# A change to a kernel

A Trainium2 kernel in Tile. Each change is traced through the code before it is run; then its result is given, and at the end why.

## The inputs

From the reference program:

~~~python
D_MODEL = 1024
BATCH = 1
SEQ = 2048
DEPTH = 2
GRID_W = 64
CHUNK = 128
Q_BLOCK = 128
D_A = D_MODEL // 2
H_A = 8
HD_A = D_A // H_A
D_B = D_MODEL // 2
HEAD_DIM = 64
H_B = D_B // HEAD_DIM
KV_HEADS = 2
Q_PER_KV = H_B // KV_HEADS
D_KV = KV_HEADS * HEAD_DIM
ROPE_AXIS_DIM = HEAD_DIM // 2
ROPE_THETA = 10000.0
EPS = 1e-6
SPLITS = (D_A, D_A, D_A, D_B, D_KV, D_KV, D_B)
D_IN = sum(SPLITS)
D_MIX = D_A + D_B
kernel_name = "hybrid_gmlp_axial_gqa_encoder"
_drawn_inputs = setup_inputs
def setup_inputs(seed: int = 0) -> dict:
    key = jax.random.key(seed)
    ks = jax.random.split(key, 12)
    f32 = jnp.float32
    x = jax.random.normal(ks[0], (BATCH, SEQ, D_MODEL), f32)
    w_in = jax.random.normal(ks[1], (DEPTH, D_MODEL, D_IN), f32) * D_MODEL ** -0.5
    w_out = jax.random.normal(ks[2], (DEPTH, D_MIX, D_MODEL), f32) * D_MIX ** -0.5
    pre_g = 1.0 + 0.05 * jax.random.normal(ks[3], (DEPTH, D_MODEL), f32)
    post_g = 1.0 + 0.05 * jax.random.normal(ks[4], (DEPTH, D_MODEL), f32)
    ln_a_g = 1.0 + 0.05 * jax.random.normal(ks[5], (DEPTH, D_A), f32)
    ln_a_b = 0.02 * jax.random.normal(ks[6], (DEPTH, D_A), f32)
    spatial_w = jax.random.normal(ks[7], (DEPTH, H_A, CHUNK, CHUNK), f32) * CHUNK ** -0.5
    spatial_b = 1.0 + 0.05 * jax.random.normal(ks[8], (DEPTH, H_A, CHUNK), f32)
    q_norm_g = 1.0 + 0.05 * jax.random.normal(ks[9], (DEPTH, HEAD_DIM), f32)
    k_norm_g = 1.0 + 0.05 * jax.random.normal(ks[10], (DEPTH, HEAD_DIM), f32)
    return {"x": x, "w_in": w_in, "w_out": w_out, "pre_g": pre_g, "post_g": post_g,
            "ln_a_g": ln_a_g, "ln_a_b": ln_a_b, "spatial_w": spatial_w, "spatial_b": spatial_b,
            "q_norm_g": q_norm_g, "k_norm_g": k_norm_g}
def setup_inputs(seed=0):
    import zlib
    import numpy as np
    out = dict(_drawn_inputs(seed))
    spreads = {}
    factors = {'ln_a_b': 3.579, 'q_norm_g': 8.0, 'k_norm_g': 8.0}
    for name, (base, spread) in spreads.items():
        noise = np.random.default_rng([zlib.crc32(name.encode()), seed]).standard_normal(out[name].shape)
        drawn = base * np.exp(spread * noise) if base else spread * noise
        out[name] = __import__('jax').numpy.asarray(drawn.astype(out[name].dtype))
    for name, factor in factors.items():
        out[name] = (out[name] * factor).astype(out[name].dtype)
    return out
~~~

## The kernel

This version passes the check below. Parts that the changes do not touch are left out, as marked.

~~~python
from contextlib import ExitStack
import concourse.bass as bass
import concourse.tile as tile
from concourse import bass_utils, mybir
from concourse.bass import ds, ts
from concourse.masks import make_identity
from concourse._compat import with_exitstack
F32 = mybir.dt.float32
F32R = mybir.dt.float32r
F16 = mybir.dt.float16
I32 = mybir.dt.int32
AF = mybir.ActivationFunctionType
# ... lines 13 to 15 left out
DRAM = bass.MemoryType.DRAM
P = 128
D = 1024
ND = D // P
GRP = 512
TPG = GRP // P
NH = 8
HD = 64
NKV = 2
EPS = 1e-6
WB = 256
C_U, C_VA, C_GA, C_Q, C_K, C_GB = 0, 512, 1024, 1536, 2048, 2304
RSQRT_MAGIC = float(0x5F3759DF)
# ... lines 29 to 31 left out
NORM_SCALE = -8192.0 / D ** 0.5
@with_exitstack
def encoder(ctx: ExitStack, tc, x, w_in, w_out, pre_g, post_g, ln_a_g, ln_a_b,
            spatial_w, spatial_b, q_norm_g, k_norm_g, rope, out):
    nc = tc.nc
    S = x.shape[1]
# ... lines 38 to 43 stand in the diff
    wp = ctx.enter_context(tc.tile_pool(name="wp", bufs=5))
    fp = ctx.enter_context(tc.tile_pool(name="fp", bufs=12))
    rowp = ctx.enter_context(tc.tile_pool(name="rowp", bufs=5))
    lay = ctx.enter_context(tc.tile_pool(name="lay", bufs=1))
    small = ctx.enter_context(tc.tile_pool(name="small", bufs=2))
    psum = ctx.enter_context(tc.tile_pool(name="psum", bufs=1, space=PSUM))
    dram = ctx.enter_context(tc.tile_pool(name="dram", bufs=1, space=DRAM))
# ... lines 51 to 53 left out
        return wp.tile(shape, dt, name=name, tag="w")
    def f_t(name, n=GRP, dt=F32):
        return fp.tile([P, n], dt, name=name, tag="f")
    def row_t(name, shape=(P, D), dt=F32):
        return rowp.tile(list(shape), dt, name=name, tag="row")
    def ps_t(name):
        return psum.tile([P, GRP], F32, name=name, tag="ps", bufs=8)
# ... lines 61 to 65 left out
            def f(*args, **kw):
                return tc.keep_in_program_order(call(*args, **kw))
            return f
    PE, ACT, DVE, POOL = Pinned(nc.tensor), Pinned(nc.scalar), Pinned(nc.vector), Pinned(nc.gpsimd)
    ident = const.tile([P, P], F32, name="ident")
    make_identity(nc, ident)
    ones1 = const.tile([1, P], F32, name="ones1")
    nc.vector.memset(ones1, 1.0)
    two = const.tile([P, 32], F32, name="two")
    nc.vector.memset(two, 2.0)
    ws_d = dram.tile([P, 2, NH * P], F32, name="ws_d")
    xn_d = [[dram.tile([P, D], F32, name=f"xn_{l}_{t}") for t in range(NT)] for l in range(DEPTH - 1)]
    q_d = [dram.tile([NH, 2, HD, GRP], F32, name=f"q_d{g}") for g in range(NG)]
# ... lines 79 to 84 stand in the diff
        return x[0, t * P:(t + 1) * P, :] if l == 0 else xn_d[l - 1][t]
    def x_dst(l, t):
        return out[0, t * P:(t + 1) * P, :] if l == DEPTH - 1 else xn_d[l][t]
    def rsqrt_steps(ms, n, tag, v):
        y = small.tile([P, n], F32, name="rs_y", tag=f"rs_y{tag}")
        t = small.tile([P, n], F32, name="rs_t", tag=f"rs_t{tag}")
        steps = [lambda: v.tensor_scalar(y.bitcast(I32), ms.bitcast(I32), -0.5, RSQRT_MAGIC, ALU.mult, ALU.add)]
        for _ in range(3):
            steps += [lambda: v.tensor_tensor(t, y, y, ALU.mult),
                      lambda: v.scalar_tensor_tensor(t, t, -0.5, ms, ALU.mult, ALU.mult),
                      lambda: v.scalar_tensor_tensor(y, t, 1.5, y, ALU.add, ALU.mult)]
        return y, steps
    def rsqrt_row_steps(ss, z, tag, v):
        m = small.tile([P, 1], F32, name="rs_m", tag=f"rs_m{tag}")
        t = small.tile([P, 1], F32, name="rs_t", tag=f"rs_t{tag}")
        steps = [lambda: v.tensor_scalar(m, ss[:, 0:1], ss[:, 1:2], D * EPS, ALU.add, ALU.add),
                 lambda: v.tensor_scalar(z.bitcast(I32), m.bitcast(I32), -0.5, RSQRT_MAGIC, ALU.mult, ALU.add)]
        for c in (-3.0, -12.0, -768.0):
            steps += [lambda: v.scalar_tensor_tensor(t, z, z, m, ALU.mult, ALU.mult),
                      lambda c=c: v.scalar_tensor_tensor(z, t, c, z, ALU.add, ALU.mult)]
        return steps
    def rsqrt(ms, n, tag):
        y, steps = rsqrt_steps(ms, n, tag, nc.vector)
        for f in steps:
# ... lines 109 to 112 left out
    class Background:
        def __init__(self):
            self.now = 0
            self.jobs = []
        def add(self, delay, f):
            self.jobs.append((self.now + delay, f))
            self.jobs.sort(key=lambda j: j[0])
        def tick(self):
            self.now += 1
            for _ in range(2):
                if self.jobs and self.jobs[0][0] <= self.now:
                    self.jobs.pop(0)[1]()
        def flush(self):
            while self.jobs:
                self.jobs.pop(0)[1]()
    bg = Background()
    PASSES = ((0, 0), (0, 1), (1, 0))
# ... lines 130 to 135 stand in the diff
            nc.sync.dma_start(self.g_pre, pre_g[self.l].rearrange("(t p) -> p t", p=P))
            self.w_kv = self.split_w(raw)
        def gains(self):
            l = self.l
            self.two = lay.tile([P, 32], F32, name="two_v")
            self.gain_q = lay.tile([P, 2, HD], F32, name="gain_q")
            self.gain_k = lay.tile([P, 2, HD], F32, name="gain_k")
            for gain, src in ((self.gain_k, k_norm_g), (self.gain_q, q_norm_g)):
                nc.sync.dma_start(gain[:, 0, :], src[l].partition_broadcast(P))
                gv = gain[:, 1, :].rearrange("p (a h i) -> p a h i", a=2, h=2)
                sv = src[l].rearrange("(a h i) -> a h i", a=2, h=2)
                for h in range(2):
                    nc.sync.dma_start(gv[:, :, h, :], sv[:, 1 - h, :].partition_broadcast(P))
            nc.vector.tensor_scalar_mul(self.gain_q, self.gain_q, HD ** -0.5)
        def spatial_weights(self):
            l = self.l
            self.lng = lay.tile([P, 4], F32, name="lng")
            nc.sync.dma_start(self.lng, ln_a_g[l].rearrange("(t p) -> p t", p=P))
            self.zbias = lay.tile([P, 4, P], F32, name="zbias")
            wsT = row_t("wsT")
            for hf in range(2):
                raw = f_t("fa")
                nc.sync.dma_start(raw.rearrange("p (g j) -> p g j", g=4),
                                  spatial_w[l, 4 * hf:4 * hf + 4].rearrange("g i j -> i g j"))
                hi = f_t("fh", dt=F32R)
                lo = f_t("fl", dt=F32R)
                def t(hf=hf, raw=raw, hi=hi, lo=lo):
                    ps = ps_t("pt")
                    for g in range(4):
                        PE.transpose(ps[:, g * P:(g + 1) * P], raw[:, g * P:(g + 1) * P], ident)
                    sl = slice(hf * GRP, (hf + 1) * GRP)
                    nc.vector.tensor_copy(wsT[:, sl], ps)
                    nc.scalar.copy(hi, wsT[:, sl])
                    nc.gpsimd.tensor_tensor(lo, wsT[:, sl], hi.bitcast(F32), ALU.subtract)
                    nc.sync.dma_start(ws_d[:, 0, sl], hi.bitcast(F32))
                    nc.sync.dma_start(ws_d[:, 1, sl], lo.bitcast(F32))
                bg.add(8 + 4 * hf, t)
            lnb = f_t("fb")
            nc.sync.dma_start(lnb, ln_a_b[l].partition_broadcast(P))
            sb = row_t("sb_row", (1, D))
            nc.sync.dma_start(sb, spatial_b[l:l + 1].rearrange("o g i -> o (g i)"))
            for c in range(4):
                def b(c=c):
                    ps = ps_t("pt")
                    PE.matmul(ps[:, 0:2 * P], lnb[:, c * P:(c + 1) * P], wsT[:, 2 * c * P:(2 * c + 2) * P],
                              start=True, stop=False)
                    PE.matmul(ps[:, 0:2 * P], ones1, sb[:, 2 * c * P:(2 * c + 2) * P], start=False, stop=True)
                    nc.vector.tensor_copy(self.zbias[0:HD, c, :], ps[0:HD, 0:P])
                    nc.vector.tensor_copy(self.zbias[HD:P, c, :], ps[HD:P, P:2 * P])
                bg.add(16 + 2 * c, b)
        def load_w(self, cols):
            raw = w_t([P, ND, WB], "w_raw", F32)
            n = WB // len(cols)
            for i, c in enumerate(cols):
                nc.sync.dma_start(raw[:, :, i * n:(i + 1) * n],
                                  w_in[self.l, :, c:c + n].rearrange("(d p) e -> p d e", p=P))
            return raw
        def split_w(self, raw):
            hi = w_t([P, ND, WB], "w_hi")
            lo = w_t([P, ND, WB], "w_lo")
            for d in range(ND):
                g = self.g_pre[:, d:d + 1]
                nc.scalar.activation(hi[:, d], raw[:, d], AF.Copy, scale=g)
                nc.vector.scalar_tensor_tensor(lo[:, d], raw[:, d], g, hi.bitcast(F32)[:, d],
                                               ALU.mult, ALU.subtract)
            return hi, lo
        def hT_jobs(self, g, tail=False):
            hT = [big_t([P, 2, ND // 2, GRP], "hT") for _ in range(2)]
            xs = [None] * TPG
# ... lines 205 to 222 stand in the diff
                        nc.scalar.activation(junk, xt[i], AF.Square, accum_out=parts[:, i:i + 1])
                    z = small.tile([P, 1], F32, name="rs_x", bufs=4)
                    for f in rsqrt_row_steps(parts, z, "x", nc.vector):
                        f()
                    for i in range(2):
                        nc.vector.tensor_scalar(xt[i], xt[i], z, 1.0 / NORM_SCALE, ALU.mult, ALU.mult)
                return f
            def trans(j, q):
                def f():
                    ps = ps_t("pt").rearrange("p (d t) -> p d t", d=4)
                    for d in range(4):
                        PE.transpose(ps[:, d, :], xs[j][q][:, d * P:(d + 1) * P], ident)
                    sl = slice(j * P, (j + 1) * P)
                    act.copy(hT[q][:, 0, :, sl], ps)
                    dve.tensor_tensor(hT[q][:, 1, :, sl], ps, hT[q].bitcast(F32)[:, 0, :, sl], ALU.subtract)
                return f
            return hT, [prep(j) for j in range(TPG)], [trans(j, q) for j in range(TPG) for q in range(2)]
        def proj_tok(self, hT, j, w, ps=None, c0=0):
            if ps is None:
                ps = ps_t("pp")
            n = 0
            for a, b in PASSES:
# ... lines 245 to 248 left out
                bg.tick()
            return ps
        def proj_ch(self, hT, w, c0):
            ps = ps_t("pp")
            n = 0
            for a, b in PASSES:
                for d in range(ND):
# ... lines 256 to 258 left out
                    if n % 4 == 0:
                        bg.tick()
            return ps
        def rope_rows(self, g, gain):
            cs = f_t("fa").rearrange("p (t a d) -> p t a d", t=TPG, a=2)
            nc.sync.dma_start(cs.rearrange("p t a d -> p t (a d)"),
                              rope[g * GRP:(g + 1) * GRP, :].rearrange("(t p) e -> p t e", p=P))
# ... lines 266 to 295 left out
        def do_kv(self, g, banks):
            k_st, k_lo, v_st, _ = self.kv
# ... lines 298 to 304 left out
            for i, kr in enumerate(krs):
                for j in range(2):
# ... lines 307 to 311 left out
                    def trans(t=t, kk=kk):
# ... lines 313 to 321 left out
        def do_q(self, g, banks, b):
            qrs = self.norm_rope([ps.rearrange("p (t h d) -> p t h d", t=2, d=HD) for ps in banks], 4,
                                 self.rope_rows(g, self.gain_q))
            for i, qr in enumerate(qrs):
                def trans(i=i, qr=qr):
# ... lines 327 to 340 left out
        def do_va(self, g, vs, ws):
# ... lines 342 to 349 left out
            for j, vh in enumerate(vs):
                nc.vector.tensor_scalar(vh, vh, mv[:, j, 0:1], rs[:, j:j + 1], ALU.subtract, ALU.mult)
                s = Obj()
                def split(s=s, vh=vh):
# ... lines 354 to 396 left out
        def scale_v(self):
            v_st, v_16 = self.kv[2:]
            v32 = v_st.bitcast(F32).rearrange("p t k d -> p (t k) d")[:, :, 0:HD]
            top = small.tile([P, 2], F32, name="v_top")
            row = small.tile([1, 1], F32, name="v_row")
            e = small.tile([P, 1], F32, name="v_exp")
# ... lines 403 to 405 left out
            def spread():
                ps = ps_t("pt")
                PE.transpose(ps[0:1, 0:P], top[:, 0:1], ident)
                nc.vector.tensor_reduce(row, ps[0:1, 0:P], AX.X, ALU.max)
                self.top = ps_t("pt")
                PE.matmul(self.top[:, 0:1], ones1, row, start=True, stop=True)
            def scale():
                nc.vector.tensor_copy(e, self.top[:, 0:1])
                ei = e.bitcast(I32)
                nc.vector.tensor_scalar(ei, ei, EXP_BITS, None, ALU.bitwise_and)
                nc.vector.tensor_scalar(ei, ei, float(64 << 23), None, ALU.max)
                nc.vector.tensor_scalar(ei, ei, -1.0, V_TOP, ALU.mult, ALU.add)
                nc.vector.tensor_scalar(self.two, two, e, None, ALU.mult)
            def apply(i):
                def f():
                    t = slice(4 * i, 4 * i + 4)
                    v = v_st[:, t].rearrange("p t k d -> p (t k d)")
                    for h in range(2):
                        sl = slice(h * GRP, (h + 1) * GRP)
                        nc.scalar.activation(v[:, sl], v.bitcast(F32)[:, sl], AF.Copy, scale=e)
                    nc.scalar.copy(v_16[:, t], v_st.bitcast(F32)[:, t, :, 0:HD])
                return f
            bg.add(4, spread)
            bg.add(6, scale)
            for i in range(NT // 4):
                bg.add(8 + i, apply(i))
        def run(self, kv, first, last_jobs, first_wo):
            self.kv = kv
            hTs = {0: first}
            halves = [list(range(h, min(h + HALF, NG))) for h in range(0, NG, HALF)]
            w_kv = self.w_kv
            for n, gs in enumerate(halves):
                if len(gs) > 1:
                    hTs[gs[1]], preps, trans = self.hT_jobs(gs[1])
                    for f in preps:
                        f()
                    for m, f in enumerate(trans):
                        bg.add(T_DELAY + 3 * m // 2, f)
                if n == 0:
# ... lines 445 to 450 stand in the diff
                    if i == len(gs) - 1:
                        w_next = self.split_w(raw)
                        raw = self.load_w([C_VA])
                    self.do_q(g, self.banked(hTs[g], w), 0)
# ... lines 455 to 457 left out
                for i, g in enumerate(gs):
# ... lines 459 to 465 left out
                ws = [row_t("ws", dt=F32R) for _ in range(2)]
# ... lines 467 to 470 left out
                for g in gs:
                    vs = []
                    for j in range(TPG):
                        ps = self.proj_tok(hTs[g], j, w[0])
                        self.proj_tok(hTs[g], j, w[1], ps, WB)
                        v = f_t("fv")
                        nc.scalar.copy(v, ps)
                        vs.append(v)
# ... lines 479 to 481 left out
                if n + 1 < len(halves):
                    blocks.append([C_K])
# ... lines 484 to 486 left out
                for b in range(2):
                    raw = self.load_w(blocks.pop(0))
                    for i, g in enumerate(gs):
# ... lines 490 to 493 left out
                for c in range(4):
                    raw = self.load_w(blocks.pop(0)) if blocks else None
                    for i, g in enumerate(gs):
                        if i == len(gs) - 1 and c == 3 and n + 1 < len(halves):
                            g2 = halves[n + 1][0]
                            hTs[g2], preps, trans = self.hT_jobs(g2)
                            for j in range(TPG):
                                preps[j]()
                            for m, f in enumerate(trans):
                                bg.add(6 + 2 * m, f)
# ... lines 504 to 507 left out
                            hTs[g] = None
                            first_wo()
                        if i == 0 and raw is not None:
                            w_next = self.split_w(raw)
                    w = w_next
                w_kv = w
                bg.flush()
    KK_DELAY = 12
    Q_DELAY = 12
    PRE = 8
    MAX_0 = 0
# ... lines 519 to 525 stand in the diff
    BATCH = 4
    N_HI = 4
# ... lines 528 to 541 stand in the diff
            def step(c, hf):
                def f():
                    if hf == 0:
                        step.raw = row_t("wo_raw")
                        nc.sync.dma_start(step.raw, w_out[l, c * P:(c + 1) * P, :])
                    sl = slice(hf * GRP, (hf + 1) * GRP)
                    hi = wo[0][c // 4][:, c % 4, sl]
                    act.copy(hi, step.raw[:, sl])
                    dve.tensor_tensor(wo[1][c // 4][:, c % 4, sl], step.raw[:, sl], hi.bitcast(F32), ALU.subtract)
                return f
            return [step(c, hf) for c in cs for hf in range(2)]
        units = [(qb, h) for qb in range(NG) for h in range(NH)]
        later = {}
        def at(k, f):
            later.setdefault(k, []).append(f)
        state = [Obj() for _ in units]
        pairs = [Obj() for _ in range(len(units) // 2)]
        def load_qm(u):
            qb, h = units[u]
            s = state[u]
            s.qm = f_t("q_m", dt=F32R)
            nc.sync.dma_start(s.qm.bitcast(F32), q_d[qb][h].rearrange("a d t -> (a d) t"))
            s.mx = small.tile([P, TPG, NG], F32, name="mx", bufs=3)
        def load_q(u):
            qb, h = units[u]
            s = state[u]
            s.qs = f_t("q_st", dt=F32R)
            nc.sync.dma_start(s.qs.bitcast(F32), q_d[qb][h].rearrange("a d t -> (a d) t"))
            s.q2 = f_t("q2", dt=F32R)
            nc.sync.dma_start(s.q2.bitcast(F32)[0:HD], q_d[qb][h, 0])
            nc.sync.dma_start(s.q2.bitcast(F32)[HD:HD + 1], m_d[qb][h:h + 1])
        def max_step(u, n, pe, dve):
            s = state[u]
            j, c = n // NG, n % NG
            kv = units[u][1] // (NH // NKV)
            ps = ps_t("pmax")
            pe.matmul(ps, s.qm[:, j * P:(j + 1) * P], k_st[:, kv, c * GRP:(c + 1) * GRP], start=True, stop=True)
            dve.tensor_reduce(s.mx[:, j, c:c + 1], ps, AX.X, ALU.max)
        def max_row(u, dve):
            s = state[u]
            s.m = small.tile([P, TPG], F32, name="m_neg", bufs=3)
            dve.tensor_reduce(s.m, s.mx, AX.X, ALU.max, negate=True)
        def stack_max(u, pe, act):
            s = state[u]
            qb, h = units[u]
            ps = ps_t("t2")
            pe.transpose(ps[0:TPG, 0:P], s.m, ident)
            rows = small.tile([TPG, P], F32R, name="m_rows")
            act.activation(rows, ps[0:TPG, 0:P], AF.Copy, bias=EXP_SHIFT)
            nc.sync.dma_start(m_d[qb][h].rearrange("(t p) -> t p", p=P), rows.bitcast(F32))
        def finish(u, k):
            qb, h = units[u]
            side = h % 2
            s, pr = state[u], pairs[u // 2]
            r, o = slice(side * HD, (side + 1) * HD), slice((1 - side) * HD, (2 - side) * HD)
            def half():
                if side == 0:
                    pr.o = f_t("o_pair")
                ACT.copy(pr.o[r], s.po[o])
            def whole():
                DVE.tensor_tensor(pr.o[r], s.po[r], pr.o[r], ALU.add)
            def den():
                s.pd = ps_t("pd")
                if u + 1 == len(units):
# ... lines 606 to 612 left out
            def den_rows():
                ACT.copy(s.acc_s[:, 0:P], s.pd[:, 0:P])
            def den_t():
                s.pd = ps_t("pd")
                PE.transpose(s.pd[:, 0:P], s.acc_s[:, 0:P], ident)
            def rden():
                s.rd = small.tile([P, TPG], F32, name="rden")
                DVE.reciprocal(s.rd, s.pd[:, 0:TPG] if u + 1 == len(units) else s.pd[:, 0:P:32])
# ... lines 621 to 638 stand in the diff
                    PE.transpose(pr.pg[:, j * P:(j + 1) * P], pr.gb[:, j, :], ident)
            def mul():
                DVE.tensor_tensor(pr.o, pr.pg, pr.o, ALU.mult)
            def split():
# ... lines 643 to 658 stand in the diff
            seq = []
            for j in range(TPG):
                s = Obj()
                def load(s=s, j=j):
                    s.y = w_t([P, ND, 2, P], "y_t")
                    nc.sync.dma_start(s.y.bitcast(F32)[:, 0:4], y_d[NG - 1][:, 0:4, :, j * P:(j + 1) * P])
                    s.o = row_t("o_t")
                def mm(n, c, a, b, hf, s=s):
                    def f():
                        if n == 0:
                            s.ps = ps_t("pout")
                        PE.matmul(s.ps, s.y[:, c, a, :], wo[b][0][:, c, hf * GRP:(hf + 1) * GRP],
                                  start=(n == 0), stop=(n == 11))
                    return f
                def evac(hf, s=s, j=j):
                    def f():
                        ACT.copy(s.o[:, hf * GRP:(hf + 1) * GRP], s.ps)
                        if hf == 1:
                            nc.sync.dma_start(a_d[j], s.o)
                    return f
                body = []
                for hf in range(2):
                    mms = [(c, a, b) for c in range(4) for a, b in PASSES]
                    body += [mm(n, *m, hf) for n, m in enumerate(mms)] + [evac(hf)]
                seq.append((load, body))
            order = [seq[0][0]] + [lambda: None] * 4
            for j in range(TPG):
                if j + 1 < TPG:
                    order.append(seq[j + 1][0])
                order += seq[j][1]
            return order
        def product(s, lhs, c, b, hf, start, stop):
            PE.matmul(s.ps[hf], lhs, wo[b][c // 4][:, c % 4, hf * GRP:(hf + 1) * GRP], start=start, stop=stop)
        def out_steps(qb):
            loads, bodies = [], []
            for j in range(TPG):
# ... lines 695 to 697 left out
                def load(s=s, j=j):
                    s.y = w_t([P, ND, 2, P], "y_t")
                    for cs in (slice(0, 4), slice(4, ND)):
                        nc.sync.dma_start(s.y.bitcast(F32)[:, cs], y_d[qb][:, cs, :, j * P:(j + 1) * P])
                def begin(s=s, t=t):
# ... lines 703 to 705 left out
                    s.ss = small.tile([P, 2], F32, name="ss_o", bufs=4)
                def mm(n, c, a, b, s, hf):
                    def f():
                        if n == 0:
                            s.ps[hf] = ps_t("pout")
                        product(s, s.y[:, c, a, :], c, b, hf, n == 0, n == 3 * ND - 1)
                    return f
                def evac(s, hf, t):
                    def f():
                        ACT.copy(s.o[:, hf * GRP:(hf + 1) * GRP], s.ps[hf])
                        ACT.activation(s.ps[hf], s.ps[hf], AF.Square, accum_out=s.ss[:, hf:hf + 1])
                        if hf == 1:
                            post_queue.extend(post_steps(s, t))
# ... lines 719 to 731 left out
        def last_steps():
# ... lines 733 to 736 left out
                def f():
                    y = w_t([P, ND, 2, P], "y_t").rearrange("p c a t -> p (c a t)")[:, 0:3 * 4 * P]
                    y = y.rearrange("p (c a t) -> p c a t", c=3, a=2)
                    nc.sync.dma_start(y.bitcast(F32), y_d[qb][:, 4:ND - 1, :, i * 2 * P:(i + 1) * 2 * P])
                    for k in range(2):
                        s = tiles[2 * i + k]
                        s.y = y[:, :, :, k * P:(k + 1) * P]
                        s.ps = [None, None]
                return f
            def load_part(i):
                def f():
                    while post_queue:
                        post_queue.pop(0)()
                    for j in (2 * i, 2 * i + 1):
                        tiles[j].o = row_t("o_t")
                        nc.sync.dma_start(tiles[j].o, a_d[j])
                        tiles[j].ss = small.tile([P, 2], F32, name="ss_o", bufs=4)
                return f
            def load_x(i):
                def f():
                    x = w_t([P, 2, D], "x_w", F32)
                    for k in range(2):
                        tiles[2 * i + k].x = x[:, k]
                        nc.sync.dma_start(x[:, k], x_src(l, qb * TPG + 2 * i + k))
                return f
            def mm(s, hf, n, c, a, b, stop):
                def f():
                    if n == 0:
                        s.ps[hf] = ps_t("pout")
                    product(s, s.y[:, c - 4, a, :], c, b, hf, n == 0, stop)
                return f
            def rest(s, j, hf):
                def f():
                    if j >= held:
                        s.ps[hf] = ps_t("pout")
                    for n, (a, b) in enumerate(PASSES):
                        product(s, last_y[a][:, j * P:(j + 1) * P], ND - 1, b, hf, n == 0 and j >= held, n == 2)
                return f
            def add(s, hf):
                def f():
                    o = s.o[:, hf * GRP:(hf + 1) * GRP]
                    DVE.tensor_tensor(o, s.ps[hf], o, ALU.add)
                return f
            def square(s, hf):
                def f():
                    ACT.activation(s.ps[hf], s.o[:, hf * GRP:(hf + 1) * GRP], AF.Square,
                                   accum_out=s.ss[:, hf:hf + 1])
                return f
            def post(i):
                def f():
                    both = [post_steps(tiles[j], qb * TPG + j, last=True) for j in (2 * i, 2 * i + 1)]
                    for pair in zip(*both):
                        post_queue.extend(pair)
                return f
            seq = []
            for j, s in enumerate(tiles):
                for hf in range(2):
                    mms = [(c, a, b) for c in range(4, ND - 1) for a, b in PASSES]
                    seq += [mm(s, hf, n, *m, j >= held and n == 8) for n, m in enumerate(mms)]
                    if j >= held:
                        seq.append(add(s, hf))
                    if j == 0:
                        seq.append([load_y(1), load_part(1)][hf])
            seq.append(load_part(0))
            seq += [None, load_x(0), load_x(1)]
            for j, s in enumerate(tiles):
                for hf in range(2):
                    seq += [rest(s, j, hf), add(s, hf), square(s, hf)]
                if j % 2 == 1:
                    seq.append(post(j // 2))
            return load_y(0), seq
        def post_steps(s, t, last=False):
            z = small.tile([P, 1], F32, name="rs_o", bufs=4)
            def gain(i):
                sl = slice(i * WB, (i + 1) * WB)
                return lambda: POOL.tensor_tensor(s.o[:, sl], s.o[:, sl], g_post[:, sl], ALU.mult)
            def add(hf):
# ... lines 814 to 825 stand in the diff
        fill_to = NH * NT
        pre = min(PRE, len(units) - 2)
        steps = TPG * NG
        base = min(MAX_0, pre * NT - 2 * NT)
        span = ((len(units) - 1) * NT - 16 - base) // (len(units) - pre)
        def before():
            n0 = 0
            for u in range(pre):
                bg.add(max(n0 - 10, 0), lambda u=u: load_qm(u))
                for n in range(steps):
                    bg.add(n0 + 4 + n, lambda u=u, n=n: max_step(u, n, PE, nc.vector))
                bg.add(n0 + steps + 6, lambda u=u: max_row(u, nc.vector))
                bg.add(n0 + steps + 8, lambda u=u: stack_max(u, PE, nc.scalar))
                n0 += steps
            bg.add(n0 + 4, lambda: load_q(0))
# ... lines 841 to 846 stand in the diff
        his = w_t([P, N_HI, GRP], "p_hi")
        fs = w_t([P, N_F, GRP], "p_f", F32)
        los = w_t([P, N_LO, GRP], "p_lo", F16)
        def p_hi(k):
            return his[:, k % N_HI]
# ... lines 852 to 855 left out
        for n, f in enumerate(wout_steps(range(4, ND), ACT, DVE)):
            at(12 + 12 * n, f)
        at(1, lambda: fill.extend(part_steps()))
        for u in range(1, len(units)):
            at(u * NT - 10, lambda u=u: load_q(u))
        for u in range(pre, len(units)):
            k0 = base + (u - pre) * span
            if k0 >= 8:
                at(k0 - 8, lambda u=u: load_qm(u))
            for n in range(steps):
                at(k0 + n * span // steps, lambda u=u, n=n: max_step(u, n, PE, DVE))
            at(k0 + span + 1, lambda u=u: max_row(u, DVE))
            at(k0 + span + 3, lambda u=u: stack_max(u, PE, ACT))
        def load_gb(u):
            qb, h = units[u]
            pairs[u // 2].gb = f_t("gb").rearrange("p (t e) -> p t e", t=TPG)
            nc.sync.dma_start(pairs[u // 2].gb, gb_d[qb][:, :, (h // 2) * P:(h // 2 + 1) * P])
        def pop_fill(n):
            for _ in range(n):
                if fill and fill[0] is None:
                    if not last_y:
                        return
                    fill.pop(0)
                if fill:
                    fill.pop(0)()
        def weight(k):
            return 2 if k >= total - 2 * NT else 1
        end = total + LAG_LO
        def sub_lo(k, engine):
            engine.tensor_tensor(p_lo(k), p_f(k), p_hi(k).bitcast(F32), ALU.subtract)
        def dve_share(k):
            n = SHARE_0 if k < NH * NT else SHARE
            return k * n // 100 != (k + 1) * n // 100
        def begin_last():
            nonlocal fill_to
            assert not fill
# ... lines 892 to 900 stand in the diff
                kv = units[u][1] // (NH // NKV)
                if i == 0 and units[u][1] % 2 == 0:
                    load_gb(u)
                ss = slice(i * P, (i + 1) * P)
                sp = ps_t("sp")
                PE.matmul(sp, k_st[:, kv, ss], s.qs, start=True, stop=False)
                PE.matmul(sp, k_lo[0:HD + 1, kv, ss], s.q2[0:HD + 1], start=False, stop=True)
                ACT.activation(p_hi(k), sp, AF.Exp)
                ACT.activation(p_f(k), sp, AF.Exp)
                if not dve_share(k):
                    sub_lo(k, POOL)
            for _ in range(2):
                if post_queue:
                    post_queue.pop(0)()
            kb = k - 1
            if 0 <= kb < total:
                u, i = kb // NT, kb % NT
                s = state[u]
                if i == 1:
                    s.acc = f_t("acc") if ACC_SBUF else ps_t("acc")
                    DVE.tensor_tensor(s.acc, p_f(kb - 1), p_f(kb), ALU.add)
                elif 1 < i < NT - 1:
                    DVE.tensor_tensor(s.acc, s.acc, p_f(kb), ALU.add)
                elif i == NT - 1:
                    s.acc_s = f_t("acc_s")
                    DVE.tensor_tensor(s.acc_s, s.acc, p_f(kb), ALU.add)
            if 0 <= kb < total and dve_share(kb):
                sub_lo(kb, DVE)
# ... lines 929 to 935 stand in the diff
            kb = k - LAG
            if 0 <= kb < total:
                u, i = kb // NT, kb % NT
                s = state[u]
                kv = units[u][1] // (NH // NKV)
                if i == 0:
                    s.po = ps_t("po")
                PE.matmul(s.po, v_st[:, i, kv, :], p_hi(kb), start=(i == 0), stop=False)
            kb = k - LAG_LO
            if 0 <= kb < total:
                u, i = kb // NT, kb % NT
                s = state[u]
                kv = units[u][1] // (NH // NKV)
                if i % BATCH == BATCH - 1:
                    for n in range(i - BATCH + 1, i + 1):
                        half = slice(n % 2 * HD, (n % 2 + 1) * HD)
                        PE.matmul(s.po[half], v_16[:, n, kv, :], p_lo(kb - i + n), start=False, stop=(n >= NT - 2))
                if i == NT - 1:
                    finish(u, k + 1)
                    if units[u][1] == NH - 1 and u + 1 < len(units):
                        fill_to = min(k + 10 + NH * NT, total - LAST_0)
                        at(k + 16, lambda qb=units[u][0]: fill.extend(out_steps(qb)))
        assert not later
# ... lines 959 to 977 stand in the diff
    for j in range(TPG):
# ... lines 979 to 990 stand in the diff
            pass
_INS = ['x', 'w_in', 'w_out', 'pre_g', 'post_g', 'ln_a_g', 'ln_a_b', 'spatial_w', 'spatial_b',
        'q_norm_g', 'k_norm_g']
def _rope_table(seq):
# ... lines 995 to 998 left out
    for p in (pos // 64, pos % 64):
        ang = p.astype(np.float32)[:, None] * inv[None, :]
        parts.append((np.cos(ang), np.sin(ang)))
# ... lines 1002 to 1004 left out
def kernel(**inputs):
# ... lines 1006 to 1014 left out
    given.append(("rope", _rope_table(shape[1])))
    for name, a in given:
        arrays[f"in_{name}_dram"] = a
        args.append(nc.dram_tensor(f"in_{name}_dram", a.shape, _mybir.dt.from_np(a.dtype), kind="ExternalInput").ap())
    args.append(nc.dram_tensor("out_0_dram", shape, _mybir.dt.float32, kind="ExternalOutput").ap())
# ... lines 1020 to 1023 left out
~~~

## The check

Each version is built for the chip and then run in the instruction-level simulator with its race detector on. The run must end, and the outputs must be finite and agree with the reference within bounds. A version can fail by a data race, a semaphore race, a deadlock, NaN or inf, wrong values, a read of memory that it has not written, or a refusal by the build. The simulator fills memory that was never written with NaN and refuses most reads of bytes that still belong to an earlier tile. Tile gives a tile its slot at its first write; tiles of one tag take their slots in the order in which the code first writes them, while other ready work may be reordered; a deadlock over slots is found when the kernel is built.

## Change 1, to the kernel above

~~~diff
--- before.py
+++ after.py
@@ -38,6 +38,7 @@
     DEPTH = w_in.shape[0]
     NT = S // P
     NG = S // GRP
+    HN = 2
     HALF = min(2, NG)
     const = ctx.enter_context(tc.tile_pool(name="const", bufs=1))
     big = ctx.enter_context(tc.tile_pool(name="big", bufs=7))
@@ -79,6 +80,7 @@
     m_d = [dram.tile([NH, GRP], F32, name=f"m_d{g}") for g in range(NG)]
     gb_d = [dram.tile([P, TPG, NH * HD], F32, name=f"gb_d{g}") for g in range(NG)]
     y_d = [dram.tile([P, ND, 2, GRP], F32, name=f"y_d{g}") for g in range(NG)]
+    h_d = [dram.tile([P, D], F32, name=f"h_d{t}") for t in range(HN * TPG)]
     a_d = [dram.tile([P, D], F32, name=f"a_d{j}") for j in range(TPG)]
     z_d = [dram.tile([P, 4, GRP], F32, name=f"z_d{g}") for g in range(NG)]
     def x_src(l, t):
@@ -130,6 +132,7 @@
     class Project:
         def __init__(self, l):
             self.l = l
+            self.stores = []
         def begin(self):
             self.g_pre = lay.tile([P, ND], F32, name="g_pre", bufs=2)
             raw = self.load_w([C_K])
@@ -205,18 +208,16 @@
             act, dve = (ACT, DVE) if tail else (nc.scalar, nc.vector)
             def prep(j):
                 def f():
-                    if tail:
-                        xt = [f_t("x_h") for _ in range(2)]
-                    else:
-                        row = row_t("x_t")
-                        xt = [row[:, 0:GRP], row[:, GRP:D]]
-                    xs[j] = xt
-                    src = x_src(self.l, g * TPG + j)
-                    if tail:
+                    done = self.l > 0 and g < HN
+                    src = h_d[g * TPG + j] if done else x_src(self.l, g * TPG + j)
+                    if done:
+                        xs[j] = xt = [f_t("x_h") for _ in range(2)]
                         for i in range(2):
                             nc.sync.dma_start(xt[i], src[:, i * GRP:(i + 1) * GRP])
-                    else:
-                        nc.sync.dma_start(row, src)
+                        return
+                    row = row_t("x_t")
+                    xs[j] = xt = [row[:, 0:GRP], row[:, GRP:D]]
+                    nc.sync.dma_start(row, src)
                     junk = ps_t("sq")
                     parts = small.tile([P, 2], F32, name="ss_x", bufs=4)
                     for i in range(2):
@@ -445,6 +446,10 @@
                     self.gains()
                 w = self.split_w(self.load_w([C_Q]))
                 for i, g in enumerate(gs):
+                    if i == ST:
+                        for f in self.stores:
+                            f()
+                        self.stores = []
                     if i == len(gs) - 1:
                         raw = self.load_w([C_Q + WB])
                     self.do_kv(g, self.banked(hTs[g], w_kv))
@@ -519,7 +524,7 @@
     SHARE_0 = 10
     SHARE = 10
     BEFORE = 2
-    T_DELAY = 9
+    T_DELAY = 12
     VA_DELAY = 5
     LAG = 3
     LAG_LO = 3
@@ -528,14 +533,26 @@
     N_F = 4
     N_LO = 8
     ACC_SBUF = 1
-    LAST_0 = 7
-    LAST_1 = 8
+    LAST_0 = 5
+    LAST_1 = 12
+    LP_A = 4
+    LP_B = 5
+    LP_C = 20
+    ST = 0
+    SA = 2
+    SB = 3
+    TA = 1
+    TB = 6
+    TC = 2
+    TD = 3
+    TE = 2
+    TF = 2
+    TG = 100
+    TH = 0
     def attend(l, kv, nxt):
         k_st, k_lo, v_st, v_16 = kv
-        g_post = row_t("g_post")
-        nc.sync.dma_start(g_post, post_g[l].partition_broadcast(P))
-        nc.gpsimd.tensor_scalar_mul(g_post, g_post, 1.0 / NORM_SCALE)
         wo = [[], []]
+        g_post = None
         def wout_steps(cs, act, dve):
             for b in range(2):
                 wo[b].append(big_t([P, ND // 2, D], "wo"))
@@ -621,18 +638,6 @@
             def gate():
                 gv = pr.gb[:, :, r]
                 DVE.tensor_tensor(gv, gv, s.rd.unsqueeze(2).broadcast_to([P, TPG, HD]), ALU.mult)
-            at(k, half)
-            at(k, whole)
-            at(k + 3, den)
-            d = 0
-            if u + 1 < len(units):
-                at(k + 4, den_rows)
-                at(k + 6, den_t)
-                d = 3
-            at(k + 4 + d, rden)
-            at(k + 5 + d, gate)
-            if side == 0:
-                return
             def gate_t():
                 pr.pg = ps_t("pg")
                 for j in range(TPG):
@@ -643,16 +648,29 @@
                 y_hi = f_t("y_hi", dt=F32R)
                 y_lo = f_t("y_lo", dt=F32R)
                 ACT.copy(y_hi, pr.o)
-                POOL.tensor_tensor(y_lo, pr.o, y_hi.bitcast(F32), ALU.subtract)
+                (DVE if u + 1 == len(units) else POOL).tensor_tensor(y_lo, pr.o, y_hi.bitcast(F32), ALU.subtract)
                 if (qb, h) == units[-1]:
                     last_y.extend([y_hi, y_lo])
                     return
                 c = 4 + h // 2
                 nc.sync.dma_start(y_d[qb][:, c, 0], y_hi.bitcast(F32))
                 nc.sync.dma_start(y_d[qb][:, c, 1], y_lo.bitcast(F32))
-            at(k + 8 + d, gate_t)
-            at(k + 9 + d, mul)
-            at(k + 10 + d, split)
+            if u + 1 == len(units):
+                for n, f in ((0, den), (1, rden), (1, gate), (1, half), (1, whole), (2, gate_t), (2, mul), (2, split)):
+                    at(k + n, f)
+                return
+            at(k, half)
+            at(k, whole)
+            at(k + 3, den)
+            at(k + 4, den_rows)
+            at(k + 6, den_t)
+            at(k + 7, rden)
+            at(k + 8, gate)
+            if side == 0:
+                return
+            at(k + 11, gate_t)
+            at(k + 12, mul)
+            at(k + 13, split)
         post_queue = []
         last_y = []
         def part_steps():
@@ -814,12 +832,28 @@
                 def f():
                     sl = slice(hf * GRP, (hf + 1) * GRP)
                     DVE.scalar_tensor_tensor(s.o[:, sl], s.o[:, sl], z, s.x[:, sl], ALU.mult, ALU.add)
-                    if last:
+                    if last and nxt is None:
                         nc.sync.dma_start(x_dst(l, t)[:, sl], s.o[:, sl])
                 return f
             steps = [gain(i) for i in range(D // WB)] + rsqrt_row_steps(s.ss, z, "o", DVE) + [add(0), add(1)]
+            def store():
+                nc.sync.dma_start(x_dst(l, t), s.o)
             if not last:
-                steps.append(lambda: nc.sync.dma_start(x_dst(l, t), s.o))
+                steps.append(store)
+            elif nxt is not None:
+                nxt.stores.append(store)
+            if nxt is not None and t < HN * TPG:
+                ss = small.tile([P, 2], F32, name="ss_o", bufs=4)
+                zh = small.tile([P, 1], F32, name="rs_o", bufs=4)
+                def square(hf):
+                    sl = slice(hf * GRP, (hf + 1) * GRP)
+                    return lambda: ACT.activation(s.x[:, sl], s.o[:, sl], AF.Square, accum_out=ss[:, hf:hf + 1])
+                def scale(hf):
+                    sl = slice(hf * GRP, (hf + 1) * GRP)
+                    return lambda: DVE.tensor_scalar(s.x[:, sl], s.o[:, sl], zh, 1.0 / NORM_SCALE,
+                                                     ALU.mult, ALU.mult)
+                steps += [square(0), square(1)] + rsqrt_row_steps(ss, zh, "o", DVE) + [scale(0), scale(1)]
+                steps.append(lambda: nc.sync.dma_start(h_d[t], s.x))
             return steps
         total = len(units) * NT
         fill = []
@@ -841,6 +875,10 @@
             if base < 8:
                 bg.add(n0 + 4, lambda: load_qm(pre))
         def first_wo():
+            nonlocal g_post
+            g_post = row_t("g_post")
+            nc.sync.dma_start(g_post, post_g[l].partition_broadcast(P))
+            nc.scalar.mul(g_post, g_post, 1.0 / NORM_SCALE)
             for f in wout_steps(range(4), nc.scalar, nc.vector):
                 f()
         yield before, first_wo
@@ -892,9 +930,11 @@
             fill.extend(last)
             fill_to = end + LAST_1
         load, last = last_steps()
+        if nxt is not None:
+            at(end + TD, nxt.begin)
         at(total - LAST_0 - 7, load)
         at(total - LAST_0, begin_last)
-        for k in range(end + 12):
+        for k in range(end + 4):
             if k < total:
                 u, i = k // NT, k % NT
                 s = state[u]
@@ -929,7 +969,7 @@
             for f in later.pop(k, []):
                 f()
             if k >= end:
-                pop_fill(6)
+                pop_fill((LP_A, LP_B, LP_C)[min(k - end, 2)])
             elif fill:
                 room = sum(weight(q) for q in range(k, max(k + 1, fill_to)))
                 pop_fill(-(-len(fill) * weight(k) // room))
@@ -959,19 +999,25 @@
         if nxt is not None:
             nxt.first, preps, trans = nxt.hT_jobs(0, True)
             for j in range(TPG):
-                bg.add(2 + 2 * j, preps[j])
-                bg.add(12 + 7 * j, trans[2 * j])
-                bg.add(14 + 7 * j, trans[2 * j + 1])
-            bg.add(4, nxt.begin)
+                bg.add(TA + j, preps[j])
+                bg.add(TB + 2 * TC * j, trans[2 * j])
+                bg.add(TB + 2 * TC * j + TC, trans[2 * j + 1])
         n = 0
-        while fill or post_queue:
+        while fill:
             pop_fill(1)
             n += 1
-            if n % 4 == 0:
+            if n % TE == 0:
                 bg.tick()
-            for _ in range(2):
+            for _ in range(TF):
+                if post_queue and len(fill) < TG:
+                    post_queue.pop(0)()
+        while bg.jobs:
+            bg.tick()
+            for _ in range(TH):
                 if post_queue:
                     post_queue.pop(0)()
+        while post_queue:
+            post_queue.pop(0)()
         bg.flush()
     layers = [Project(l) for l in range(DEPTH)]
     layers[0].first, preps, trans = layers[0].hT_jobs(0)
@@ -979,12 +1025,15 @@
         preps[j]()
         if j == 1:
             layers[0].begin()
-    for f in trans:
+    for f in trans[:2]:
         f()
+    for m, f in enumerate(trans[2:]):
+        bg.add(SA + SB * (m // 2) , f)
     for l in range(DEPTH):
         kv = [big_t([P, NKV, S], "k_st"), big_t([P, NKV, S], "k_lo"), big_t([P, NT, NKV, 2 * HD], "v_st")]
         kv.append(lay.tile([P, NT, NKV, HD], F16, name="v_16"))
-        nc.gpsimd.memset(kv[1].bitcast(F32)[HD:HD + 1], 1.0)
+        nc.sync.dma_start(kv[1].bitcast(F32)[HD:HD + 1].rearrange("p k (n i) -> p (k n) i", i=P),
+                          ones1.unsqueeze(1).broadcast_to([1, NKV * S // P, P]))
         att = attend(l, kv, layers[l + 1] if l + 1 < DEPTH else None)
         layers[l].run(kv, layers[l].first, *next(att))
         for _ in att:
~~~

### Trace

1. Hunks in order.
- `HN = 2`; DRAM tiles `h_d[0..7]`, each [128, 1024]; list `self.stores`.
- `prep`: for `l > 0` and `g < 2` two tag "f" tiles load from `h_d`, then return; otherwise a tag "row" tile.
- `run`: stores are issued at `i == ST` (0), after `split_w(load_w([C_Q]))`.
- Constants: `T_DELAY` 12, `LAST_0` 5, `LAST_1` 12, `TH` 0 and others.
- `g_post` (tag "row") moves to `first_wo`, scaled on ScalarE.
- `finish`: new timetable for the last unit; its `y_lo` on DVE.
- `post_steps`: last stores deferred; square, rsqrt, scale into `s.x`, store to `h_d[t]`.
- `nxt.begin` at `end + 3`; loop `range(end + 4)`; new `pop_fill` counts; new tail loops.
- Layer 0: six transposes go to `bg`; the ones row of `k_lo` comes by DMA from `ones1`.

2. Numbers: NT = 16, NG = 4, 32 units, total = 512, end = 515, k runs 0..518. `load` at 500, `begin_last` at 507.

3. Does `assert not later` hold? Unit 31 reaches `i == 15` at kb = 511, k = 514, so `finish(31, 515)` places work at 515, 516, 517. Unit 30 finishes with k = 499, last entry 507. `nxt.begin` sits at 518, the last trip. The `at(k + 16, out_steps)` entries fall at 146, 274, 402. All are popped.

4. Order inside the last finish. k = 515: `den` takes `pd`; for the last unit its body is left out, but `rden` reads `s.pd[:, 0:TPG]` on that branch and does not need `den_rows`. k = 516: `rden`, `gate`, `half`, `whole` in list order; `gate` reads `s.rd` just written, `whole` reads `pr.o[r]` after `half`. k = 517: `gate_t`, `mul`, `split`, so `last_y` is filled before that trip's `pop_fill(20)`. `acc_s` was written at kb = 511, k = 512, ahead of `den`. The DVE subtract has two SBUF inputs, both starting at partition 0: legal.

5. Who writes `h_d[t]` before it is read? `post_steps` for t = 0..7 in layer 0 comes from `out_steps(0)` and `out_steps(1)`, whose steps drain two per k long before 515. Reads are in `hT_jobs(0, True)` in the tail and `hT_jobs(1)` in layer 1's `run`, both traced later. Groups 2, 3 take `x_src`. The value: `zh` from `rsqrt_row_steps(ss, zh, ...)` times `1.0 / NORM_SCALE`, the expression `prep` applies. `square` and `scale` overwrite `s.x` after `add(0), add(1)` have read it, and `s.o` is only read. `x_dst` still gets `s.o`, so the residual `xn_d` is intact.

6. Small slots. `ss` and `zh` share tags "ss_o", "rs_o" (4 slots). Per tile the writes run `s.ss`, `z`, `ss`, `zh`. A tile body holds 48 matmul steps; its 29 post steps (4 + 8 + 2 + 1 + 2 + 8 + 2 + 1 + store = 4+8+2+1+2+8+2+1 = 28, the store counted once) drain at two per k, 14 trips, while a tile takes about 30 trips of fill. At most two or three tiles of a tag are live. The second `rsqrt_row_steps` with tag "o" takes `m`, `t` from 2 slots; the first pair's last reader precedes the second pair's first write. No cycle.

7. `g_post`: `first_wo` is called in `run`, in the last half, before the attention loop resumes; `gain` reads the closure variable afterwards, so it is never `None`. `nc.scalar.mul` in place on SBUF fp32 is allowed. It frees one row slot through most of `run`.

8. Deferred stores. With `last=True` and `nxt` set, `nxt.stores.append(store)` runs when `post(i)` is popped. The stores for t = 12..15 are traced in layer 1's `run`, half 0, i = 0, after `while post_queue` has traced every `add`. `xn_d[0][12..15]` is read by `hT_jobs(3)` in half 1, later. The data order closes.

9. Row slots under the deferral (5 slots). Live at the end of layer 0: `g_post` and four `tiles[j].o`, all five. `g_post` is released after the last `gain`. The four `o` tiles stay until the stores. Between the tail and the stores, who asks for a row tile? Tail preps: "f" tiles. Half 0 preps of group 1: `done` is true, "f" tiles again; this is what `HN = 2` buys. `gains` uses `lay`. `spatial_weights` takes `wsT` and `sb_row`; its call stands in a line of `run` that is not printed. If it lies before the stores it needs two rows with one free, the second waiting on a store that is queued later on the sync queue. The printed hunk shows only `self.gains()` directly before `w = ...`, so the printed lines show no such request.

10. "w" slots (5) at the tail. `his`, `fs`, `los` hold three; `load_y(0)` at 500 the fourth, `load_y(1)` the fifth. `los` is last read at k = 514. `load_x(0)`, `load_x(1)` come after the `None`, at k ≥ 517, into slots freed from `his`, `fs`, `los`. At 518 `later.pop` runs `begin`: `raw` takes the third freed slot, then `hi`, `lo` need the two `y` tiles. Are their readers traced by then? `y` is read by the `mm` steps that stand before `None`; `None` was popped at 517 only if everything ahead of it was gone. Ahead stand 72 matmuls, adds and 3 loads, about 80 steps of some 110. With `fill_to` = 527, room at 507 is 5·2 + 15 = 25: about 9 steps per trip for 507..511 (≈44), about 4 to 5 for 512..514 (≈13), then 4, 5, 20: ≈86 by 517, and 20 more at 518. The `y` readers are thus traced at or just before 517, ahead of `begin`. `load_x` falls at 517 or just after `begin` at 518; in the second case `raw`, `hi`, `lo` take the three slots and the x tiles take the freed `y` slots. Both fit; slot waits depend only on work traced earlier.

11. "f" slots (12). Tail: eight `x_h` plus `y_hi`, `y_lo`, with `o_pair`, `gb`, `acc`, `acc_s`, `qs`, `q2` already finished: 10. Layer 1 half 0: eight `x_h` of group 1, consumed from tick 12 to 22, during the first `banked` call; the tail's eight were consumed in the tail loops, before `bg.flush()`. It fits.

12. Tail loops. `while bg.jobs` ticks until empty; with `TH = 0` the post queue waits, then drains. preps at 1..4 precede trans at 6..20, so `xs[j]` is set. The pinned transposes read only `x_h`, independent of post steps.

13. Layer 0 start. `trans[2:]` at ticks 2, 2, 5, 5, 8, 8, two jobs per tick. `proj_tok` for tile j reads `hT[..., j*128:(j+1)*128]`; it ticks once per pass, 3 per tile by the indentation. Tile 1 starts after tick 3, tile 2 after tick 6, tile 3 after tick 9: each slice is written first. The body of `banked` is left out. Group 1's transposes start at tick 12, where group 0's 12 ticks end, and run to 22 (tile j at 12+3j, 13+3j). Is tile 0 of group 1 ready? Its second half is due at tick 13, yet group 1's projection would begin after tick 12 unless `split_w`, `do_kv` or `banked` add ticks or lateness. The old value 9 gave 9, 10 against 12. With 3 ticks per tile, `hT[1]` columns 0..127 are read in pass 0 before tick 13, never written. Lines 245 to 248 are cut: the printed `bg.tick()` has 16 spaces, inside `for a, b in PASSES` only if no deeper block; `for a, b` is at 12 spaces, so its body is at 16, one tick per pass. Unprinted ticks in `banked` or `do_kv` could shift this; none is printed.

14. Ones row: source partition 0, step-0 repeat of 32 × 128; the skill's DMA page allows a repeating source. Destination partition 64, 4096 elements, each named once.

15. Weighing. Slots and deferred data close on printed lines. The one count that fails is step 13: tile 0, q = 1 of group 1 is due at 12 + 3·1//2 = 13, one tick after its first read on the printed tick rate; later tiles (16, 19, 22 against 15, 18, 21) miss likewise. A read traced before its write meets memory not yet written. This rests on 12 ticks per `banked`; the row-slot question ranks second. The forecast is an unwritten read.

Verdict before the run: it reads memory that it has not written, or goes out of bounds (chance of passing: 42 in 100).

### Result

The version deadlocked.

~~~text
DeadlockException: Deadlock detected!
Tile x_t_298 (needed by I-299, InstDMACopy from kernel.py::220) is waiting for a slot of tag 'row' of pool 'rowp' (bufs=5); all of that tag's slots are held by x_t_160, x_t_201, x_t_220, x_t_260, x_t_279.
Tile gain_k_15548 (needed by I-15549, InstDMACopy from kernel.py::147) is waiting for a slot of tag 'gain_k' (without tag= or offset=, a tile's tag is its name) of pool 'lay' (bufs=1); all of that tag's slots are held by gain_k_338.
Tile gain_q_15547 (needed by I-15552, InstDMACopy from kernel.py::147) is waiting for a slot of tag 'gain_q' (without tag= or offset=, a tile's tag is its name) of pool 'lay' (bufs=1); all of that tag's slots are held by gain_q_337.
Tile lng_16323 (needed by I-16324, InstDMACopy from kernel.py::156) is waiting for a slot of tag 'lng' (without tag= or offset=, a tile's tag is its name) of pool 'lay' (bufs=1); all of that tag's slots are held by lng_1151.
Tile w_hi_970 (needed by I-972, InstActivation from kernel.py::201) is waiting for a slot of tag 'w' of pool 'wp' (bufs=5); all of that tag's slots are held by w_hi_183, w_hi_348, w_lo_184, w_lo_349, w_raw_773.
If the tiles on a line above must be live at the same time, raise bufs= for their tag or give some of them another tag.
  line 1069, in kernel: with _tile.TileContext(nc) as tc:
~~~

## Trying a fix

The first line of the message is a wait for a "row" slot in layer 0. The startup code traces four `prep` calls but only `trans[:2]`, so the row tiles of tokens 1, 2 and 3 of group 0 stay live: x_t_160, x_t_201, x_t_220. Their transposes are put in `bg` at ticks 2, 5 and 8. Before any tick, `run` traces all four preps of group 1: x_t_260 and x_t_279 fill the five slots, x_t_298 is the sixth live tile. Its squares write `ps_t("sq")`, ahead in code order of the "ps" tiles of the deferred transposes, which alone can free x_t_160. That closes the cycle. The loop `for m, f in enumerate(trans[2:])` sets it off; the w, gain and lng lines follow from it. A repair must trace each further prep after a transpose pair that frees a row. Delaying two preps of group 1 keeps the deferral that the change wanted.

~~~diff
--- before.py
+++ after.py
@@ -439,6 +439,9 @@
                 if len(gs) > 1:
                     hTs[gs[1]], preps, trans = self.hT_jobs(gs[1])
-                    for f in preps:
-                        f()
+                    for j, f in enumerate(preps):
+                        if self.l == 0 and n == 0 and j > 1:
+                            bg.add(SA + 1 + SB * (j - 2), f)
+                        else:
+                            f()
                     for m, f in enumerate(trans):
                         bg.add(T_DELAY + 3 * m // 2, f)
~~~

Preps 2 and 3 of group 1 now fall at ticks 3 and 6, after the transposes at 2 and 5, so at most five row tiles are live. Their own transposes are due from tick 18, so their inputs exist by then. Group 0 runs a K and a Q projection first, likely 24 ticks, which covers T_DELAY 12. The main risk is a second fault hidden behind this one: "f" slots in layer 1, or the deferred stores and tail. Chance of passing: 70 in 100.

The patched version passed the check.

The run confirms that the cycle is gone and no second fault followed. The patch cures the fault: at most five `x_t` tiles are live in the startup. The row tiles `wsT` and `sb_row` are allocated by a call that stands in a left-out line, so for them only the run speaks. It gives up the early start of two loads. "A repair must" is too strong: more slots, or another tag for some of the tiles, would also break the cycle. The patch touches none of the w, gain and lng tiles, and their waits ended too. The patched version was not run on a chip.

## Why change 1 failed

The check's rule decides the case: tiles of one tag are first written in code order, so a wait for a slot cannot end by work that first writes a tile of another tag, if the work behind the wait must first write an earlier tile of that same tag. Before the change, `for f in trans: f()` ran ahead of `run`, which left `g_post` and group 1's four rows: five in all for `bufs=5`.

On a chip. The build stops while the instructions are being ordered, so no program exists and nothing reaches a chip.

The trace in hindsight. Step 9 counted rows only at the layer boundary: "Half 0 preps of group 1: `done` is true, "f" tiles again". That holds for layer 1; in layer 0 `done` is false. Step 13 visited `trans[2:]` but checked only that `hT` is written before it is read, not that each deferred transpose keeps an `x_t` row live. Step 15's "Slots and deferred data close on printed lines" is therefore false.

The forecast fault assumed 12 ticks before group 1's projection, but the printed loop first runs `self.do_q(g, self.banked(hTs[g], w), 0)` on group 0. At step 13's own rate that makes 24 ticks, past the last transpose at 22, so step 13's "never written" is false, and so is step 11's "during the first `banked` call". The patched version keeps `T_DELAY = 12`, and its run showed no unwritten read.

Step 6's "29 post steps" is 28. Step 10's "room at 507 is 5·2 + 15 = 25" is also false: `weight(k)` is 2 for every `k >= total - 2 * NT`, so the room is 20·2 = 40. Each trip from 507 to 514 pops 6 of some 110 steps, and about 77, not 86, are popped by 517. With about 80 steps ahead of `None`, the step's "The `y` readers are thus traced at or just before 517" does not follow; the exact count depends on `held`, which is not printed.

To carry over. When a change defers the last readers of pooled tiles into background jobs, count the live tiles of that tag at each later allocation traced before those jobs, for the first layer as well as the others. If the count exceeds `bufs`, check whether a shared tag orders the releasing work behind the waiting tile.
